# A change to a kernel

A Trainium2 kernel in raw Bass. Each change is traced through the code before it is run; then its result is given, and at the end why.

## The inputs

From the reference program:

~~~python
D_MODEL = 1024
BATCH = 1
SEQ = 256
DEPTH = 2
N_MEM = 256
DN_HEADS = 4
DN_DK = 128
DN_DV = 128
DN_CONV = 4
DN_CHUNK = 64
SWA_HEADS = 8
SWA_KV_HEADS = 2
SWA_DH = 64
WINDOW = 128
XA_HEADS = 4
XA_DH = 128
D_FF = 2816
N_BRANCH = 3
BRANCH_W = 512
DEEPNORM_ALPHA = (2 * DEPTH) ** 0.25
DEEPNORM_BETA = (8 * DEPTH) ** -0.25
LN_EPS = 1e-5
RMS_EPS = 1e-6
NEG_INF = -1e30
IN_SPLITS = (DN_HEADS * DN_DK, DN_HEADS * DN_DK, DN_HEADS * DN_DV, DN_HEADS, DN_HEADS,
             DN_HEADS * DN_DV, SWA_HEADS * SWA_DH, SWA_KV_HEADS * SWA_DH, SWA_KV_HEADS * SWA_DH,
             XA_HEADS * XA_DH, N_BRANCH * D_MODEL)
D_IN = sum(IN_SPLITS)
VALUE_SEGMENTS = (2, 8)
GROUP_WIDTH = D_MODEL // 4
N_GROUPS = 5
MIX_WIDTH = N_GROUPS * GROUP_WIDTH
POOL_WINDOWS = (2, 4, 8, 16)
POOL_CH = GROUP_WIDTH // len(POOL_WINDOWS)
CONV_WIDTH = 31
SHORT_CONV_WIDTH = 3
DIFF_HEADS = 4
DIFF_HEAD_DIM = GROUP_WIDTH // (2 * DIFF_HEADS)
MEM_HEADS = 4
Q_BLOCK = 128
PEER_HEADS = 8
def setup_inputs(seed=0):
    out = dict(first_inputs(seed))
    for name, value in second_inputs(seed + 1).items():
        if name != "x":
            out[name + "_2"] = value
    return out
def setup_inputs(seed=0):
    import zlib
    import numpy as np
    out = dict(_drawn_inputs(seed))
    spreads = {}
    factors = {'mem': 4.434,
     'mem_ln_g': 8.0,
     'mem_ln_b': 8.0,
     'dn_a_log': 2.8,
     'dn_norm_w': 8.0,
     'swa_sinks': 8.0,
     'w_mem_kv': 3.291,
     'conv_ln_g_2': 5.393,
     'conv_ln_b_2': 5.619,
     'diff_qk_norm_2': 5.92,
     'diff_subln_2': 6.026,
     'mem_norm_2': 4.252,
     'mem_qk_norm_2': 4.002,
     'group_norm_2': 2.775,
     'norm_ffn_2': 7.8}
    for name, (base, spread) in spreads.items():
        noise = np.random.default_rng([zlib.crc32(name.encode()), seed]).standard_normal(out[name].shape)
        drawn = base * np.exp(spread * noise) if base else spread * noise
        out[name] = __import__('jax').numpy.asarray(drawn.astype(out[name].dtype))
    for name, factor in factors.items():
        out[name] = (out[name] * factor).astype(out[name].dtype)
    return out
~~~

## The kernel

This version passes the check below. Parts that the changes do not touch are left out, as marked.

~~~python
import math
from contextlib import ExitStack
import numpy as np
import concourse.bass as bass
from concourse import mybir
F32 = mybir.dt.float32
U32 = mybir.dt.uint32
ALU = mybir.AluOpType
ACT = mybir.ActivationFunctionType
AX = mybir.AxisListType
P = 128
D = 1024
KC = D // P
T = 256
TT = T // P
DEPTH = 2
F = 2816
FC = F // P
HEADS = 4
CHUNK = 64
SW_HEADS = 8
# ... lines 22 to 28 left out
RING = 3
BANKS = 3
GU_SLABS = FC
# ... lines 32 to 38 left out
OUT_SLABS = 4
FFN1_AT = (0, 2)
MEM_AT = GU_SLABS + DOWN_SLABS
WIN_AT = MEM_AT + MEM_SLABS
BR_AT = WIN_AT + WIN_SLABS
# ... lines 44 to 49 stand in the diff
V_BANKS = ((2, 0), (1, 0))
assert SLABS % RING == 0
LAST = 3
HALF = 512
W_SLABS = GU_SLABS + DOWN_SLABS
W_X, W_Y = (0, 1, 7), (6, 5, 2)
# ... lines 56 to 63 stand in the diff
CONST_AT = {name: P * i for i, name in enumerate(CONSTS)}
CHUNK_COL = P * len(CONSTS)
CONST_COLS = CHUNK_COL + 2
LN_G, LN_B = 0, 3 * KC
CONV_W = 6 * KC
CONV_TAPS = 4
# ... lines 70 to 75 left out
    def __init__(self, sem, per_layer, before=0):
        self.sem, self.per_layer, self.before = sem, per_layer, before
    def at(self, layer, n):
        return layer * self.per_layer + (self.before + n)
class Steps:
    def __init__(self, eng, sem):
        self.eng, self.sem, self.n = eng, sem, 0
    def did(self, instruction):
        instruction.then_inc(self.sem, 1)
        self.n += 1
    def join(self):
        self.eng.wait_ge(self.sem, self.n)
# ... lines 88 to 90 left out
    def sig(name, per_layer, before=0):
        return Signal(sem(name), per_layer, before)
    def in_turn(name, *counts):
        one, at, all_ = sem(name), 0, sum(counts)
# ... lines 95 to 100 left out
def first_block(nc, stack, bank, x_tok, x_in, x_rows, stream, wba, params, mem_rows, mem_ln, ln_rows, consts):
    sem, sig, in_turn = signals_of(nc, stack)
    with ExitStack() as ctx:
# ... lines 104 to 108 left out
        hid = sb("hid", 24 * T)
        arena = sb("arena", 24 * T)
        ktail = sb("ktail", TT, 2, HEADS, P)
        o_sw = sb("o_sw", HEADS, T)
# ... lines 113 to 120 left out
        mem_n = sb("mem_n", KC, T)
        hidden = hid[:, 0:FC * T].rearrange("p (j t) -> p j t", t=T)
# ... lines 123 to 128 left out
        pad = sb("pad", 3, 2, CONV_TAPS - 1 + T)
        conv = sb("conv", 2, T)
        kT = sb("kT", HEADS, T)
        qT = sb("qT", HEADS, T)
        z = sb("z", HEADS, T)
        xaq = sb("xaq", HEADS, T)
        swq = sb("swq", HEADS, T)
        kz = sb("kz", 2, T)
        vz = sb("vz", TT, 2, P)
        kmem = sb("kmem", HEADS, T)
        vmem = sb("vmem", TT, HEADS * P)
# ... lines 140 to 145 left out
        X = sb("X", TT, HEADS, P)
        Y = sb("Y", TT, HEADS, P)
        Q = sb("Q", TT, HEADS, P)
        qkT = sb("qkT", TT, HEADS, P)
# ... lines 150 to 155 left out
        silu_sb = o_sw
# ... lines 157 to 166 left out
        def by_tile(t):
            return t[:, :, :, :].rearrange("p a h c -> p (a h c)")
        def by_head(t):
            return t[:, :, :].rearrange("p h t -> p (h t)")
        t_space = ((by_tile(dec), by_tile(at_)), (by_tile(lt), by_tile(X)), (by_head(z), by_head(o_xa)))
# ... lines 172 to 186 stand in the diff
        mem_loaded = sem("mem_loaded")
        gb_loaded = sig("gb_loaded", 48)
        slab_loaded = [sig(f"slab_loaded{k}", 16 * (SLABS // RING)) for k in range(RING)]
        slab_done = sig("slab_done", SLABS, RING)
        silu_ready = sig("silu_ready", 2 * FC)
        hid_ready = sig("hid_ready", 2 * FC, BANKS)
        p1_copied = sig("p1_copied", 2 * (FC + 1))
        gu_done = sig("gu_done", 2 * FC)
        gu_summed = sig("gu_summed", 2 * FC)
        t_ready = sig("t_ready", 2 * W_SLABS)
        xs_ready = sig("xs_ready", 8)
        hs_ready = sig("hs_ready", 12)
# ... lines 199 to 202 left out
        z_dve = sig("z_dve", 6, 2)
# ... lines 204 to 207 left out
        x_tok_ready = sig("x_tok_ready", 6)
# ... lines 209 to 250 left out
        def sync(sp, during_last):
            sp.sem_inc(slab_done.sem, RING)
            def fetch(n):
                sp.wait_ge(slab_done.sem, n + 1)
                sp.dma_start(ring[:, n % RING].rearrange("p b n -> p (b n)"),
                             stream[n]).then_inc(slab_loaded[n % RING].sem, 16)
            sp.dma_start(x[:, :, :], x_in).then_inc(x_loaded, 16)
            for n in range(RING):
                fetch(n)
            sp.dma_start(y, mem_rows).then_inc(mem_loaded, 16)
            sp.dma_start(memln[:, :], mem_ln).then_inc(mem_loaded, 16)
            sp.dma_start(cst[:, :], consts).then_inc(in_loaded, 16)
            sp.dma_start(prm_all[:, :, :], params).then_inc(in_loaded, 16)
            sp.dma_start(wba_all[:, :, :], wba).then_inc(in_loaded, 16)
# ... lines 265 to 275 stand in the diff
                pe.wait_ge(slab_loaded[s % RING].sem, slab_loaded[s % RING].at(l, 16 * (s // RING + 1)))
                return ring[:, s % RING]
            def two_tiles(out, w, rhs):
                for half in range(2):
                    for k in range(KC):
                        last = mm(out[:, half * T:half * T + T], w[:, half * KC + k, :], rhs[:, k, :],
                                  start=(k == 0), stop=(k == KC - 1))
                return last
            def x_waits(l, n, tt):
                pe.wait_ge(x_dve.sem, x_dve.at(l, 2 * n + tt + 1))
                pe.wait_ge(x_act.sem, x_act.at(l, 2 * n + tt + 1))
            def to_channels(l, n, tt, src):
                of_memory = l == 0 and n < 0
                b = LN_BANK
                pe.wait_ge(z_dve.sem, z_dve.at(l, 2 * n + tt + 1))
                if not of_memory:
                    pe.wait_ge(z_act.sem, z_act.at(l, 2 * n + tt + 1))
                for c in range(KC):
                    last = nc.tensor.transpose(bank[b + c // 4][:, (c % 4) * P:(c % 4) * P + P],
                                               src[:, tt, c * P:c * P + P], c_("ident"))
                last.then_inc(zT_done.sem, 1)
            def by_rows(l, n, lhs, chunks, at, ready):
# ... lines 298 to 326 left out
                for w in tail[1:]:
# ... lines 328 to 335 stand in the diff
                    last.then_inc(slab_done.sem, 1)
            def ffn_by_seven(l, f, at):
                n, first = 2 * f - 1, l == 0 and f == 0
                def free(j):
                    if j == W_X.index(K_AHEAD_BANK) and not first:
                        pe.wait_ge(mem_evac.sem, mem_evac.at(1, 1 if l == 0 else 2))
                    if j >= BANKS:
                        pe.wait_ge(gu_summed.sem, gu_summed.at(l, f * FC + j - BANKS + 1))
# ... lines 344 to 349 left out
                def both_tiles(j):
                    w, out_x, out_y = ring[:, (at + j) % RING], bank[W_X[j % BANKS]], bank[W_Y[j % BANKS]]
# ... lines 352 to 358 stand in the diff
                        return last
                    def sum_ready(m):
                        if j == 0:
# ... lines 362 to 379 stand in the diff
                first_tile(1)
                if not first:
                    to_channels(l, n, 1, y)
                first_tile(2)
                if not first:
                    x_waits(l, n, 1)
                for j in range(GU_SLABS):
# ... lines 387 to 389 left out
                    if first and j == GU_SLABS // 2:
                        pe.wait_ge(in_loaded, IN_ALL)
                        to_channels(0, -1, 0, y)
# ... lines 393 to 398 stand in the diff
                    pair = ring[:, (at + GU_SLABS + w) % RING].rearrange("p b n -> p (b n)")
                    lo, hi = hidden[:, 2 * w, :], hidden[:, 2 * w + 1, :]
                    if i == 1:
                        lhs, rhs = lo[:, 0:P], pair[:, 0:HALF]
# ... lines 403 to 418 stand in the diff
                rows_ready(0)
                sums_ready(0)
                for i in (3, 2, 6, 7, 4):
                    product(0, i)
                pe.wait_ge(gu_summed.sem, gu_summed.at(l, f * FC + GU_SLABS))
                product(0, 1).then_inc(slab_done.sem, 1)
                product(0, 5)
                for w in range(1, DOWN_SLABS - LAST):
# ... lines 427 to 430 left out
                    product(w, 3).then_inc(slab_done.sem, 1)
# ... lines 432 to 444 left out
                for i in (6, 5, 7, 4):
                    for w in tail:
                        if i == 6 and w == tail[-1]:
                            sums_ready(w)
                        last = product(w, i)
# ... lines 450 to 478 stand in the diff
            for l in range(DEPTH):
                ffn_by_seven(l, 0, FFN1_AT[l])
                if l == 0:
                    for s in range(2):
                        w = slab(l, MEM_AT + s)
                        two_tiles(bank[s], w, mem_n).then_inc(slab_done.sem, 1)
                        if s == 0:
                            x_waits(l, 0, 0)
                            to_channels(l, 0, 1, y)
                    pe.wait_ge(mem_evac.sem, mem_evac.at(l, 1))
                for s in range(2):
                    if l > 0 and s == 1:
                        x_waits(l, 0, 0)
# ... lines 492 to 779 left out
                for r in range(3 * KC):
# ... lines 781 to 783 left out
                    if r % 2 == 0 and use >= BANKS:
                        pe.wait_ge(mg_read.sem, mg_read.at(l, 2 * (use - BANKS) + 2))
                    for k in range(4):
                        last = mm(bank[use % BANKS][:, (r % 2) * T:(r % 2) * T + T], w4[:, 4 * (r % 4) + k, :],
                                  branch[r % 3][:, k, :], start=(k == 0), stop=(k == 3))
                    if r % 4 == 3:
                        last.then_inc(slab_done.sem, 1)
# ... lines 791 to 802 stand in the diff
                step.did(fn(eps[:, 2:3], eps[:, 0:1], ACT.Sqrt))
                step.join()
# ... lines 805 to 812 left out
            def by_channel(l, n, tt, dst, gain, shift):
                act.wait_ge(zT_done.sem, zT_done.at(l, 2 * n + tt + 1))
                for c in range(KC // 2, KC):
                    last = fn(dst[:, c, tt * P:tt * P + P], bank[LN_BANK + 1][:, (c % 4) * P:(c % 4) * P + P], ACT.Identity,
                              bias=shift[:, c:c + 1], scale=gain[:, c:c + 1])
                last.then_inc(x_act.sem, 1)
# ... lines 819 to 821 left out
            def rows_of_gain(l, n):
                act.dma_start(gb, ln_rows[3 * l + n]).then_inc(gb_loaded.sem, 16)
# ... lines 824 to 832 stand in the diff
                            root(0, -1, tt)
# ... lines 834 to 853 stand in the diff
                   ACT.Copy).then_inc(mem_evac.sem, 1)
# ... lines 855 to 858 left out
            for l in range(DEPTH):
# ... lines 860 to 1049 left out
                root_table()
                for tt in range(TT):
                    scaled(l, 1, tt)
# ... lines 1053 to 1062 stand in the diff
                        if tt == 1:
                            next_keys(1)
                        by_channel(l, 2, tt, x, *norm_params(l, 2))
        def vector(dve, step, during_last):
# ... lines 1067 to 1101 left out
            def by_channel(l, n, tt, dst, gain, shift):
                dve.wait_ge(zT_done.sem, zT_done.at(l, 2 * n + tt + 1))
                for c in range(KC // 2):
                    last = v.tensor_scalar(dst[:, c, tt * P:tt * P + P], bank[LN_BANK][:, c * P:c * P + P], gain[:, c:c + 1],
                                           shift[:, c:c + 1], ALU.mult, ALU.add)
                last.then_inc(x_dve.sem, 1)
            def weight_sums(l, f, at, i):
                slab = at + i
                loaded = slab_loaded[slab % RING]
                dve.wait_ge(loaded.sem, loaded.at(l, 16 * (slab // RING + 1)))
                if i >= GU_SLABS + 3:
                    dve.wait_ge(slab_done.sem, slab_done.at(l, slab - 1))
                elif i >= 3:
                    dve.wait_ge(gu_done.sem, gu_done.at(l, f * FC + i - 2))
# ... lines 1116 to 1122 stand in the diff
                step.did(v.tensor_tensor(t2, b22, t1, ALU.subtract))
                step.join()
                v.tensor_tensor(t4, b21, t2, ALU.subtract).then_inc(t_ready.sem, 1)
            def x_sums(l, f):
# ... lines 1127 to 1129 left out
                else:
                    for tt in range(TT):
                        dve.wait_ge(x_dve.sem, x_dve.at(l, 2 * n + tt + 1))
# ... lines 1133 to 1144 stand in the diff
                dve.wait_ge(hid_ready.sem, hid_ready.at(l, f * FC + end))
                a11, a12 = hidden[:, 4 * g:end:2, 0:P], hidden[:, 4 * g + 1:end:2, 0:P]
                a21, a22 = hidden[:, 4 * g:end:2, P:T], hidden[:, 4 * g + 1:end:2, P:T]
                s1, s2, s3, s4 = (hidden_sums(2 * g, q)[:, 0:pairs, :] for q in range(1, 5))
# ... lines 1149 to 1153 left out
                v.tensor_tensor(s4, a12, s2, ALU.subtract).then_inc(hs_ready.sem, 1)
            def ffn_by_seven(l, f, at):
                if l == 0 and f == 0:
                    weight_sums(l, f, at, 0)
# ... lines 1158 to 1164 stand in the diff
                    step.did(v.tensor_tensor(r[:, 0:8:4, :], r[:, 7, :].unsqueeze(1).broadcast_to([P, 2, P]),
                                             pairs(out_x[:, P:3 * P]), ALU.add))
# ... lines 1167 to 1170 left out
                    step.did(v.tensor_tensor(r[:, 3, :], r[:, 6, :], out_y[:, 0:P], ALU.add))
                    v.tensor_tensor(r[:, 1:3, :], r[:, 5:7, :], pairs(out_y[:, 2 * P:4 * P]), ALU.add).then_inc(gu_summed.sem, 1)
                    weight_sums(l, f, at, j + 2)
# ... lines 1174 to 1186 stand in the diff
                if not (l == 0 and n == 0):
                    dve.wait_ge(x_tok_ready.sem, x_tok_ready.at(l, 2 * n))
                def part(of, tt, half):
                    return of[:, tt, half * HALF:half * HALF + HALF]
# ... lines 1191 to 1215 left out
                done(6)
# ... lines 1217 to 1223 stand in the diff
                half_sums(1, 0)
# ... lines 1225 to 1231 stand in the diff
                shift = prm_all[:, l, LN_B + n * KC:LN_B + n * KC + KC]
# ... lines 1233 to 1251 stand in the diff
                row = x_tok[:, tt, 0:HALF]
# ... lines 1253 to 1264 stand in the diff
                    for tt in range(TT):
# ... lines 1266 to 1273 left out
            dve.sem_inc(hid_ready.sem, BANKS)
# ... lines 1275 to 1281 left out
            for l in range(DEPTH):
# ... lines 1283 to 1523 left out
                for r in range(3 * KC):
# ... lines 1525 to 1530 left out
                    if n > 0:
# ... lines 1532 to 1535 left out
                            step.join()
# ... lines 1537 to 1550 stand in the diff
                for n in range(3):
                    pool.wait_ge(gb_loaded.sem, gb_loaded.at(l, 16 * (n + 1)))
                    for tt in range(TT):
                        pool.wait_ge(z_dve.sem, z_dve.at(l, 2 * n + tt + 1))
                        pool.wait_ge(z_act.sem, z_act.at(l, 2 * n + tt + 1))
                        final = l == DEPTH - 1 and n == 2
# ... lines 1557 to 1560 left out
                        g.tensor_tensor(row, row, gb[:, 1, part], ALU.add).then_inc(rows_by_pool if final else x_tok_ready.sem, 1)
    return sync, tensor, scalar, vector, gpsimd, rows_by_dve, rows_by_pool, cst
GROUP = 256
GT = GROUP // P
N_GROUPS = 5
EPS2 = 1e-6
POOL_EDGE = 8
TAPS = 31
FIRST_TAPS = 16
S_TAPS = 3
DF_HEADS, DF_DH = 4, 32
MA_HEADS, MA_DH = 4, 64
# ... lines 1573 to 1584 left out
SLABS2 = S_WQ + PEER_HEADS
# ... lines 1586 to 1592 stand in the diff
SLOT_AT = (0, 1, 2, 3, 4, 6, 7, 5)
# ... lines 1594 to 1628 left out
def second_block(nc, stack, bank, x_tok, stream, params, mem_rows, consts, keys, ffn_rows, peer_uv, out, rows_by_dve, rows_by_pool,
                 first_ident):
    sem, sig, in_turn = signals_of(nc, stack, "b_")
    with ExitStack() as ctx:
# ... lines 1633 to 1636 left out
        arena = sb("arena2", 68 * T + 3 * edged)
# ... lines 1638 to 1664 left out
        memh = sb("memh", KC, T)
# ... lines 1666 to 1685 left out
        dvz = sb("dvz", TT, DF_HEADS, P)
        mvz = sb("mvz", TT, MA_HEADS, P)
        pp = sb("pp", GT, POOL_EDGE + T + POOL_EDGE)
        cpad = sb("cpad", GT, TAPS - 1 + T)
        spad = sb("spad", GT, S_TAPS - 1 + T)
# ... lines 1691 to 1711 left out
        mem_scaled = sem("mem_scaled")
        mem_t = sem("mem_t")
        mem_copied = sem("mem_copied")
        slab_loaded = [sem(f"slab_loaded{k}") for k in range(RING2)]
        slab_done = sig("slab_done", SLABS2, RING2)
# ... lines 1717 to 1787 left out
        def sync(sp):
            for n in range(RING2, DEPTH * SLABS2):
                if n % SLABS2 == S_DQ:
                    sp.wait_ge(u_used.sem, u_used.at(n // SLABS2 - 1, GATHERS - 2))
                fetch(sp, n)
                if n % SLABS2 == S_OUT:
                    l = n // SLABS2
                    sp.wait_ge(slab_done.sem, slab_done.at(l, S_DV + 1))
                    sp.dma_start(wq0.rearrange("p b n -> p (b n)"),
                                 stream[l * (SLABS2 + 1) + QUERY0_SLAB]).then_inc(wq0_loaded, 16)
            for tt in range(TT):
                for half in range(2):
                    sp.wait_ge(x_done.sem, x_done.at(DEPTH - 1, 2 * tt + half + 1))
                    part = slice(half * HALF, half * HALF + HALF)
# ... lines 1802 to 1817 stand in the diff
            def slab(l, s):
                n = l * SLABS2 + s
                pe.wait_ge(slab_loaded[n % RING2], 16 * (n // RING2 + 1))
                return ring[:, n % RING2]
            def to_channels(l, n, tt):
                b = t_banks(l, n, tt)
                if n == 0:
                    pe.wait_ge(xz_dve.sem, xz_dve.at(l, tt + 1))
                    pe.wait_ge(xz_act.sem, xz_act.at(l, tt + 1))
                else:
                    pe.wait_ge(tok_ready.sem, tok_ready.at(l, tt + 1))
                for c in range(KC):
                    last = tr(bank[b[c // 4]][:, (c % 4) * P:(c % 4) * P + P], tok[:, tt, c * P:c * P + P], c_("ident"))
                last.then_inc(t_done.sem, 1)
# ... lines 1832 to 1834 left out
            def two_tiles(out_, w, rhs):
                for half in range(2):
                    for k in range(KC):
                        last = mm(out_[:, half * T:half * T + T], w[:, half * KC + k, :], rhs[:, k, :],
                                  start=(k == 0), stop=(k == KC - 1))
                return last
# ... lines 1841 to 2119 left out
        def mem_scalar(act, step, j):
            fn = nc.scalar.activation
            if j == MEM2_AT:
# ... lines 2123 to 2127 left out
                for tt in range(TT):
                    step.did(fn(ss[:, tt, 1:2], ss[:, tt, 0:1], ACT.Ln, bias=eps[:, 0:1], scale=1.0 / D))
# ... lines 2130 to 2142 stand in the diff
            for c in chunks:
                last = nc.scalar.activation(memg[:, c, :], memh[:, c, :], ACT.Copy, scale=prm[:, M_MEM + c:M_MEM + c + 1])
            if c == KC - 1:
                last.then_inc(memg_ready.sem, 1)
        def scalar(act, step):
# ... lines 2148 to 2159 left out
            def root_table():
                step.did(fn(eps[:, 2:3], eps[:, 0:1], ACT.Sqrt))
                step.join()
# ... lines 2163 to 2165 left out
            def by_channel(l, n, tt):
                act.wait_ge(t_done.sem, t_done.at(l, 2 * n + tt + 1))
                b = t_banks(l, n, tt)[1]
                if n == 0:
                    for c in range(4, KC):
                        last = fn(xn[:, c, tt * P:tt * P + P], bank[b][:, (c - 4) * P:(c - 4) * P + P], ACT.Copy,
                                  scale=prm[:, M_NORM + c:M_NORM + c + 1])
                else:
                    last = fn(xn[:, 4:8, tt * P:tt * P + P], bank[b][:, :].rearrange("p (c t) -> p c t", c=4), ACT.Copy)
                last.then_inc(xn_act.sem, 1)
            for l in range(DEPTH):
# ... lines 2177 to 2343 left out
                if l < DEPTH - 1:
                    root_table()
# ... lines 2346 to 2365 stand in the diff
            def over_root(l, n, tt):
# ... lines 2367 to 2369 left out
                if n == 0:
                    v.tensor_scalar(tok[:, tt, 0:HALF], x_tok[:, tt, 0:HALF], ss[:, tt, 2:3], None, ALU.mult).then_inc(xz_dve.sem, 1)
                else:
                    stt(tok[:, tt, :], x_tok[:, tt, :], ss[:, tt, 2:3], gffn, ALU.mult, ALU.mult).then_inc(tok_ready.sem, 1)
            def by_channel(l, n, tt):
                dve.wait_ge(t_done.sem, t_done.at(l, 2 * n + tt + 1))
                b = t_banks(l, n, tt)[0]
                if n == 0:
                    for c in range(4):
                        last = v.tensor_scalar(xn[:, c, tt * P:tt * P + P], bank[b][:, c * P:c * P + P],
                                               prm[:, M_NORM + c:M_NORM + c + 1], None, ALU.mult)
                else:
                    last = v.tensor_copy(xn[:, 0:4, tt * P:tt * P + P], bank[b][:, :].rearrange("p (c t) -> p c t", c=4))
                last.then_inc(xn_dve.sem, 1)
# ... lines 2384 to 2609 left out
                def product(n):
                    tt, k, slot = n // TOPK % TT, n % TOPK, n % SLOTS
                    loaded = row_loaded[slot]
                    dve.wait_ge(loaded.sem, loaded.at(l, 16 * (n // SLOTS + 1)))
                    u = row_slot(n)[:, 0:D]
                    v.tensor_tensor_reduce(u, u, tok[:, tt, :], 1.0, 0.0, ALU.mult, ALU.add,
                                           dots[:, tt, k:k + 1]).then_inc(u_used.sem, 1)
# ... lines 2617 to 2709 left out
        for at, name in ((FFN1_AT[l], "ffn1"), (FFN2_AT[l], "ffn2")):
# ... lines 2711 to 2767 left out
    def two_tiles(w):
        return tiles_of(w).transpose(1, 0, 2, 3).reshape(P, BLOCKS, P)
# ... lines 2770 to 2774 left out
        at = {S_POOL: 0, S_CONV: 256, S_GATE: 512, S_DQ: 768, S_DK: 1024, S_H: 1536, S_BG: 1792, S_CG: 2048, S_UM: 2304}
# ... lines 2776 to 2789 left out
        for at, name in ((M_NORM, "norm_mix_2"), (M_MEM, "mem_norm_2"), (M_PSCALE, "pool_scale_2"),
                         (M_CG, "conv_ln_g_2"), (M_CB, "conv_ln_b_2"), (M_GROUP, "group_norm_2")):
            cols = by_partition(a[name][l])
            o[:, at:at + cols.shape[1]] = cols
        for at, name, taps in ((M_DW, "conv_dw_2", TAPS), (M_SW, "sconv_w_2", S_TAPS)):
            o[:, at:at + GT * taps] = np.asarray(a[name][l]).reshape(taps, GT, P).transpose(2, 1, 0).reshape(P, GT * taps)
        for at, g in ((M_DQ, a["diff_qk_norm_2"][l][0]), (M_DK, a["diff_qk_norm_2"][l][1]), (M_SUB, a["diff_subln_2"][l]),
                      (M_MQ, a["mem_qk_norm_2"][l][0]), (M_MK, a["mem_qk_norm_2"][l][1])):
# ... lines 2798 to 2816 left out
        half = [np.minimum(t + w // 2, T) - np.maximum(t - w // 2, 0) for w in (2 << (2 * i), 4 << (2 * i))]
# ... lines 2818 to 2831 left out
        bank = [ctx.enter_context(nc.psum_tensor(f"bank{i}", [P, 512], F32)) for i in range(8)]
# ... lines 2833 to 2839 left out
        act_step, dve_step, pool_step = (ctx.enter_context(nc.semaphore(n)) for n in ("act_step", "dve_step", "pool_step"))
# ... lines 2841 to 2875 left out
~~~

## The check

Each version is built for the chip and then run in the instruction-level simulator with its race detector on. The run must end, and the outputs must be finite and agree with the reference within bounds. A version can fail by a data race, a semaphore race, a deadlock, NaN or inf, wrong values, a read of memory that it has not written, or a refusal by the build. The simulator fills memory that was never written with NaN and refuses most reads of bytes that still belong to an earlier tile.

## Change 1, to the kernel above

~~~diff
--- before.py
+++ after.py
@@ -44,6 +44,8 @@
 OUT_AT = BR_AT + BR_SLABS
 FFN2_AT = (OUT_AT + OUT_SLABS + 1, OUT_AT + OUT_SLABS)
 MEM_STATS_AT, GB_AT = 4, 12
+EARLY_AFTER = (6, 7) + tuple(range(GU_SLABS + 3, GU_SLABS + 8))
+EARLY_IN_GU = 2
 SLABS = OUT_AT + OUT_SLABS + GU_SLABS + DOWN_SLABS
 K_AHEAD_AT = (OUT_AT + OUT_SLABS, SLABS + 1)
 K_AHEAD_BANK = 7
@@ -56,8 +58,8 @@
 W_ACC = {1: 0, 2: 1, 6: 3, 3: 4, 5: 6, 7: 5, 4: 2}
 LN_BANK = 3
 ACC_AT = (0, 7, 10)
-def seven_products(l, f):
-    return l < DEPTH - 1 or f == 0
+def last_stage(l, f):
+    return l == DEPTH - 1 and f == 1
 LEVELS = (1, 2, 4, 8, 16, 32)
 CONSTS = ["ident", "ones", "mean_dv", "cum", "same_chunk", "chunk0", "chunk1", "decay_bias"]
 CONSTS += [f"level{b}" for b in LEVELS] + ["sw_first", "sw_prev", "sw_own"]
@@ -172,15 +174,36 @@
         x_space = (by_tile(Y), by_tile(Q))
         h_space = (by_tile(qkT), by_tile(kbe), by_tile(vb), by_tile(qdec), by_head(xaq), by_head(swq))
         r_space = (by_head(kT), by_head(qT))
-        p1_sum, u2_sum, u3_sum = (arena[:, n * T:n * T + HALF] for n in (16, 18, 20))
-        def weight_sum(i, q):
-            return t_space[i % 3][(q - 1) // 2][:, (q - 1) % 2 * HALF:(q - 1) % 2 * HALF + HALF]
-        def x_sum(q):
-            return x_space[(q - 1) // 2][:, (q - 1) % 2 * HALF:(q - 1) % 2 * HALF + HALF].rearrange("p (k t) -> p k t", t=P)
+        p_space = tuple(arena[:, n * T:n * T + HALF] for n in (16, 18, 20))
+        flat_x = x[:, :, :].rearrange("p c t -> p (c t)")
+        flat_mem = mem_n[:, :, :].rearrange("p c t -> p (c t)")
+        last_gu_space = ((by_head(kT), by_head(qT)), (by_head(xaq), by_head(swq)))
+        last_down_space = ((by_tile(Q)[:, 0:HALF], by_tile(Q)[:, HALF:D], by_tile(qkT)[:, 0:HALF], flat_mem[:, 0:HALF]),
+                           tuple(arena[:, n * T:n * T + HALF] for n in (16, 18, 20, 22)),
+                           tuple(flat_x[:, n * HALF:n * HALF + HALF] for n in range(4)))
+        last_x_space = (by_head(z), pad[:, :, :, :].rearrange("p a b t -> p (a b t)"))
+        last_h_space = (hid[:, FC * T:FC * T + HALF], by_head(o_sw)[:, 0:HALF], by_head(o_sw)[:, HALF:D])
+        last_r_space = (by_head(kmem), vmem[:, :, :].rearrange("p a n -> p (a n)"))
+        last_p_space = tuple(hid[:, n * HALF:n * HALF + HALF] for n in range(3))
+        def weight_sum(s, i, q):
+            if last_stage(*s) and i >= GU_SLABS:
+                return last_down_space[(i - GU_SLABS) % 3][q - 1]
+            space = last_gu_space[i % 2] if last_stage(*s) else t_space[i % 3]
+            return space[(q - 1) // 2][:, (q - 1) % 2 * HALF:(q - 1) % 2 * HALF + HALF]
+        def x_sum(s, q):
+            space = last_x_space if last_stage(*s) else x_space
+            return space[(q - 1) // 2][:, (q - 1) % 2 * HALF:(q - 1) % 2 * HALF + HALF].rearrange("p (k t) -> p k t", t=P)
         def hidden_sums(pair, q):
             return h_space[pair // 2].rearrange("p (a q t) -> p a q t", a=2, q=4)[:, :, q - 1, :]
-        def outputs_of(j):
-            return r_space[j % 2].rearrange("p (b t) -> p b t", t=P)
+        def hidden_sum(s, pair, q):
+            if last_stage(*s):
+                return last_h_space[pair % 3][:, (q - 1) * P:q * P]
+            return hidden_sums(pair, q)[:, pair % 2, :]
+        def outputs_of(s, j):
+            space = last_r_space if last_stage(*s) else r_space
+            return space[j % 2].rearrange("p (b t) -> p b t", t=P)
+        def product_sums(s):
+            return last_p_space if last_stage(*s) else p_space
         in_loaded = sem("in_loaded")
         IN_ALL = 64
         x_loaded = sem("x_loaded")
@@ -265,11 +288,14 @@
             sp.dma_start(x_tok[:, :, :], x_rows).then_inc(in_loaded, 16)
             for n in range(RING, DEPTH * SLABS):
                 fetch(n)
-                early = n - ((DEPTH - 1) * SLABS + FFN2_AT[DEPTH - 1] + 6)
-                if 0 <= early < EARLY_LOADS:
-                    if early == 0:
+                early = n - ((DEPTH - 1) * SLABS + FFN2_AT[DEPTH - 1])
+                if early in EARLY_AFTER:
+                    i = EARLY_AFTER.index(early)
+                    if i == 0:
                         sp.wait_ge(slab_done.sem, slab_done.at(DEPTH - 1, FFN2_AT[DEPTH - 1]))
-                    during_last(sp, early)
+                    if i == EARLY_IN_GU:
+                        sp.wait_ge(hid_ready.sem, hid_ready.at(DEPTH - 1, 2 * FC))
+                    during_last(sp, i)
         def tensor(pe, during_last):
             mm = nc.tensor.matmul
             def slab(l, s):
@@ -328,8 +354,7 @@
                     for r in range(2):
                         last = part(w, r, 1, 0)
                 last.then_inc(acc_done.sem, 1)
-                if l < DEPTH - 1 or n < 2:
-                    to_channels(l, n, 0, y)
+                to_channels(l, n, 0, y)
                 for w in tail[1:]:
                     for r in range(2):
                         last = part(w, r, 1, 1)
@@ -352,7 +377,7 @@
                     free(j)
                     pe.wait_ge(t_ready.sem, t_ready.at(l, f * W_SLABS + j + 1))
                     def t_of(q):
-                        return weight_sum(j, q).rearrange("p (k n) -> p k n", n=P)
+                        return weight_sum((l, f), j, q).rearrange("p (k n) -> p k n", n=P)
                     def product(out, weights, rhs):
                         for k in range(KC // 2):
                             last = mm(out, weights[:, k, :], rhs[:, k, :], start=(k == 0), stop=(k == KC // 2 - 1))
@@ -362,18 +387,18 @@
                             pe.wait_ge(xs_ready.sem, xs_ready.at(l, 4 * f + m))
                     def of_slab():
                         sum_ready(4)
-                        return product(out_y[:, 2 * P:3 * P], w[:, 3 * KC // 2:2 * KC, :], x_sum(4))
+                        return product(out_y[:, 2 * P:3 * P], w[:, 3 * KC // 2:2 * KC, :], x_sum((l, f), 4))
                     if j > 0:
                         of_slab().then_inc(slab_done.sem, 1)
                     product(out_y[:, 3 * P:4 * P], t_of(4), x[:, KC // 2:KC, P:T])
                     sum_ready(1)
-                    product(out_y[:, P:2 * P], t_of(3), x_sum(3))
+                    product(out_y[:, P:2 * P], t_of(3), x_sum((l, f), 3))
                     sum_ready(2)
-                    product(out_y[:, 0:P], t_of(1), x_sum(1))
+                    product(out_y[:, 0:P], t_of(1), x_sum((l, f), 1))
                     sum_ready(3)
                     if j == 0:
                         of_slab().then_inc(slab_done.sem, 1)
-                    product(out_x[:, 2 * P:3 * P], t_of(2), x_sum(2)).then_inc(gu_done.sem, 1)
+                    product(out_x[:, 2 * P:3 * P], t_of(2), x_sum((l, f), 2)).then_inc(gu_done.sem, 1)
                 if not first:
                     x_waits(l, n, 0)
                 first_tile(0)
@@ -393,6 +418,8 @@
                     if first and j == GU_SLABS // 2 + 1:
                         x_waits(0, -1, 0)
                         to_channels(0, -1, 1, y)
+                    if last_stage(l, f):
+                        during_last(pe, j)
                 if first:
                     x_waits(0, -1, 1)
                 def product(w, i):
@@ -403,16 +430,16 @@
                     elif i == 2:
                         lhs, rhs = hi[:, 0:P], pair[:, D:D + HALF]
                     elif i == 3:
-                        lhs, rhs = hidden_sums(w, 4)[:, w % 2, :], pair[:, D + HALF:2 * D]
+                        lhs, rhs = hidden_sum((l, f), w, 4), pair[:, D + HALF:2 * D]
                     elif i == 4:
-                        lhs, rhs = hi[:, P:T], weight_sum(GU_SLABS + w, 4)
+                        lhs, rhs = hi[:, P:T], weight_sum((l, f), GU_SLABS + w, 4)
                     else:
                         q = {5: 1, 6: 2, 7: 3}[i]
-                        lhs, rhs = hidden_sums(w, q)[:, w % 2, :], weight_sum(GU_SLABS + w, q)
+                        lhs, rhs = hidden_sum((l, f), w, q), weight_sum((l, f), GU_SLABS + w, q)
                     return mm(bank[W_ACC[i]][:, :], lhs, rhs, start=(w == 0), stop=(w == DOWN_SLABS - 1))
                 def rows_ready(w):
                     slab(l, at + GU_SLABS + w)
-                    pe.wait_ge(hs_ready.sem, hs_ready.at(l, 6 * f + w // 2 + 1))
+                    pe.wait_ge(hs_ready.sem, hs_ready.at(l, 6 * f + (w if last_stage(l, f) else w // 2) + 1))
                 def sums_ready(w):
                     pe.wait_ge(t_ready.sem, t_ready.at(l, f * W_SLABS + GU_SLABS + w + 1))
                 pe.wait_ge(gu_summed.sem, gu_summed.at(l, f * FC + GU_SLABS - 1))
@@ -450,29 +477,10 @@
                         if i == 5 and w == tail[0]:
                             last.then_inc(slab_done.sem, 1)
                     last.then_inc(acc_done.sem, 1)
-                to_channels(l, 2 * f, 0, y)
-            def ffn(l, f, at):
-                for j in range(GU_SLABS):
-                    w = slab(l, at + j)
-                    out = bank[j % BANKS]
-                    if j > 0:
-                        pe.wait_ge(hid_ready.sem, hid_ready.at(l, f * FC + j - BANKS + 1))
-                        two_tiles(out, w, x).then_inc(slab_done.sem, 1)
-                    else:
-                        n = 2 * f - 1
-                        for tt in range(TT):
-                            if tt == 1:
-                                to_channels(l, n, 1, y)
-                            x_waits(l, n, tt)
-                            for half in range(2):
-                                for k in range(KC):
-                                    last = mm(out[:, half * T + tt * P:half * T + tt * P + P], w[:, half * KC + k, :],
-                                              x[:, k, tt * P:tt * P + P], start=(k == 0), stop=(k == KC - 1))
-                        last.then_inc(slab_done.sem, 1)
-                    during_last(pe, j)
-                def ready(k):
-                    pe.wait_ge(hid_ready.sem, hid_ready.at(l, f * FC + k + 1))
-                by_rows(l, 2 * f, hidden, FC, at + GU_SLABS, ready)
+                if last_stage(l, f):
+                    pe.wait_ge(z_dve.sem, z_dve.at(l, 2 * 2 + 1))
+                else:
+                    to_channels(l, 2 * f, 0, y)
             def next_keys(s):
                 two_tiles(bank[K_AHEAD_BANK], slab(0, K_AHEAD_AT[s]), mem_n).then_inc(slab_done.sem, 1)
             pe.wait_ge(x_loaded, 16)
@@ -791,12 +799,11 @@
                 def merged_ready(k):
                     pe.wait_ge(mg_ready.sem, mg_ready.at(l, k + 1))
                 by_rows(l, 1, merged, KC, OUT_AT, merged_ready)
-                if seven_products(l, 1):
+                if l < DEPTH - 1:
                     next_keys(0)
-                    ffn_by_seven(l, 1, FFN2_AT[l])
+                ffn_by_seven(l, 1, FFN2_AT[l])
+                if l < DEPTH - 1:
                     next_keys(1)
-                else:
-                    ffn(l, 1, FFN2_AT[l])
         def scalar(act, step, during_last):
             fn = nc.scalar.activation
             def root_table():
@@ -824,9 +831,9 @@
             def ffn_by_seven(l, f, at):
                 for j in range(GU_SLABS):
                     act.wait_ge(gu_done.sem, gu_done.at(l, f * FC + j + 1))
-                    fn(outputs_of(j)[:, 7, :], bank[W_X[j % BANKS]][:, 0:P], ACT.Copy).then_inc(p1_copied.sem, 1)
+                    fn(outputs_of((l, f), j)[:, 7, :], bank[W_X[j % BANKS]][:, 0:P], ACT.Copy).then_inc(p1_copied.sem, 1)
                     act.wait_ge(gu_summed.sem, gu_summed.at(l, f * FC + j + 1))
-                    fn(silu_sb[:, j % BANKS, :].rearrange("p (a t) -> p a t", a=TT), outputs_of(j)[:, 0:4:2, :],
+                    fn(silu_sb[:, j % BANKS, :].rearrange("p (a t) -> p a t", a=TT), outputs_of((l, f), j)[:, 0:4:2, :],
                        ACT.Silu).then_inc(silu_ready.sem, 1)
                     if l == 0 and f == 0 and j == MEM_STATS_AT:
                         for tt in range(TT):
@@ -834,20 +841,13 @@
                     if l == 0 and f == 0 and 0 <= j - GU_SLABS // 2 < TT:
                         act.wait_ge(mem_loaded, 32)
                         by_channel(0, -1, j - GU_SLABS // 2, mem_n, memln[:, 0:KC], memln[:, KC:2 * KC])
+                    if last_stage(l, f):
+                        during_last(act, j)
                     if j == GB_AT:
                         act.wait_ge(x_tok_ready.sem, x_tok_ready.at(l, 4 * f))
                         rows_of_gain(l, 2 * f)
                 act.wait_ge(acc_done.sem, acc_done.at(l, ACC_AT[2 * f] + 1))
-                fn(p1_sum, bank[W_ACC[1]][:, :], ACT.Copy).then_inc(p1_copied.sem, 1)
-                root_table()
-            def ffn(l, f, at):
-                for j in range(GU_SLABS):
-                    act.wait_ge(slab_done.sem, slab_done.at(l, at + j + 1))
-                    fn(silu_sb[:, j % BANKS, :], bank[j % BANKS][:, 0:T], ACT.Silu).then_inc(silu_ready.sem, 1)
-                    during_last(act, j)
-                    if j == GB_AT:
-                        act.wait_ge(x_tok_ready.sem, x_tok_ready.at(l, 4 * f))
-                        rows_of_gain(l, 2 * f)
+                fn(product_sums((l, f))[0], bank[W_ACC[1]][:, :], ACT.Copy).then_inc(p1_copied.sem, 1)
                 root_table()
             def keys_of(s, b):
                 fn(kmem[:, 2 * s:2 * s + 2, :].rearrange("p h t -> p (h t)"), bank[b][:, :],
@@ -1053,10 +1053,7 @@
                     if l < DEPTH - 1 and tt == 1:
                         next_keys(0)
                     by_channel(l, 1, tt, x, *norm_params(l, 1))
-                if seven_products(l, 1):
-                    ffn_by_seven(l, 1, FFN2_AT[l])
-                else:
-                    ffn(l, 1, FFN2_AT[l])
+                ffn_by_seven(l, 1, FFN2_AT[l])
                 for tt in range(TT):
                     scaled(l, 2, tt)
                     if l < DEPTH - 1:
@@ -1116,7 +1113,7 @@
                 w = ring[:, slab % RING].rearrange("p b n -> p (b n)")
                 b11, b_1, b_2, b22 = (w[:, n * HALF:n * HALF + HALF] for n in range(4))
                 b12, b21 = (b_2, b_1) if i < GU_SLABS else (b_1, b_2)
-                t1, t2, t3, t4 = (weight_sum(i, q) for q in range(1, 5))
+                t1, t2, t3, t4 = (weight_sum((l, f), i, q) for q in range(1, 5))
                 step.did(v.tensor_tensor(t1, b12, b11, ALU.subtract))
                 step.did(v.tensor_tensor(t3, b22, b12, ALU.subtract))
                 dve.wait_ge(step.sem, step.n - 1)
@@ -1133,12 +1130,26 @@
                         dve.wait_ge(x_act.sem, x_act.at(l, 2 * n + tt + 1))
                 a11, a12 = x[:, 0:KC // 2, 0:P], x[:, KC // 2:KC, 0:P]
                 a21, a22 = x[:, 0:KC // 2, P:T], x[:, KC // 2:KC, P:T]
-                v.tensor_tensor(x_sum(3), a11, a21, ALU.subtract).then_inc(xs_ready.sem, 1)
-                v.tensor_tensor(x_sum(1), a21, a22, ALU.add).then_inc(xs_ready.sem, 1)
+                s1, s2, s3, s4 = (x_sum((l, f), q) for q in range(1, 5))
+                v.tensor_tensor(s3, a11, a21, ALU.subtract).then_inc(xs_ready.sem, 1)
+                v.tensor_tensor(s1, a21, a22, ALU.add).then_inc(xs_ready.sem, 1)
                 dve.wait_ge(xs_ready.sem, xs_ready.at(l, 4 * f + 2))
-                v.tensor_tensor(x_sum(2), x_sum(1), a11, ALU.subtract).then_inc(xs_ready.sem, 1)
+                v.tensor_tensor(s2, s1, a11, ALU.subtract).then_inc(xs_ready.sem, 1)
                 dve.wait_ge(xs_ready.sem, xs_ready.at(l, 4 * f + 3))
-                v.tensor_tensor(x_sum(4), a12, x_sum(2), ALU.subtract).then_inc(xs_ready.sem, 1)
+                v.tensor_tensor(s4, a12, s2, ALU.subtract).then_inc(xs_ready.sem, 1)
+            def one_pair_sums(l, f, w):
+                dve.wait_ge(hid_ready.sem, hid_ready.at(l, f * FC + (2 if w == 0 else FC)))
+                if w >= 3:
+                    dve.wait_ge(slab_done.sem, slab_done.at(l, FFN2_AT[l] + GU_SLABS + w - 1))
+                a11, a12 = hidden[:, 2 * w, 0:P], hidden[:, 2 * w + 1, 0:P]
+                a21, a22 = hidden[:, 2 * w, P:T], hidden[:, 2 * w + 1, P:T]
+                s1, s2, s3, s4 = (hidden_sum((l, f), w, q) for q in range(1, 5))
+                step.did(v.tensor_tensor(s1, a21, a22, ALU.add))
+                step.did(v.tensor_tensor(s3, a11, a21, ALU.subtract))
+                dve.wait_ge(step.sem, step.n - 1)
+                step.did(v.tensor_tensor(s2, s1, a11, ALU.subtract))
+                step.join()
+                v.tensor_tensor(s4, a12, s2, ALU.subtract).then_inc(hs_ready.sem, 1)
             def pair_sums(l, f, g):
                 end = min(4 * g + 4, FC)
                 pairs = (end - 4 * g) // 2
@@ -1158,7 +1169,7 @@
                 x_sums(l, f)
                 weight_sums(l, f, at, 1)
                 for j in range(GU_SLABS):
-                    r, out_x, out_y = outputs_of(j), bank[W_X[j % BANKS]], bank[W_Y[j % BANKS]]
+                    r, out_x, out_y = outputs_of((l, f), j), bank[W_X[j % BANKS]], bank[W_Y[j % BANKS]]
                     def pairs(b):
                         return b.rearrange("p (a t) -> p a t", a=2)
                     dve.wait_ge(p1_copied.sem, p1_copied.at(l, f * (FC + 1) + j + 1))
@@ -1174,13 +1185,23 @@
                     dve.wait_ge(silu_ready.sem, silu_ready.at(l, f * FC + j + 1))
                     v.scalar_tensor_tensor(pairs(hidden[:, j, :]), pairs(silu_sb[:, j % BANKS, :]), 0.5, r[:, 1:4:2, :], ALU.mult,
                                            ALU.mult).then_inc(hid_ready.sem, 1)
-                    if j % 4 == 3 or j == GU_SLABS - 1:
+                    if last_stage(l, f):
+                        if j == 3:
+                            one_pair_sums(l, f, 0)
+                        during_last(dve, j)
+                    elif j % 4 == 3 or j == GU_SLABS - 1:
                         pair_sums(l, f, j // 4)
                     if l == 0 and f == 0:
                         memory_norm(j)
+                if last_stage(l, f):
+                    one_pair_sums(l, f, 1)
                 for i in range(GU_SLABS + 2, W_SLABS):
+                    if last_stage(l, f):
+                        one_pair_sums(l, f, i - GU_SLABS)
                     weight_sums(l, f, at, i)
             def norm_by_seven(l, n, before_last=None):
+                final = last_stage(l, n // 2)
+                p1_sum, u2_sum, u3_sum = product_sums((l, n // 2))
                 dve.wait_ge(in_loaded, IN_ALL)
                 gain = prm_all[:, l, LN_G + n * KC:LN_G + n * KC + KC]
                 shift = prm_all[:, l, LN_B + n * KC:LN_B + n * KC + KC]
@@ -1217,7 +1238,10 @@
                 step.did(v.tensor_tensor(u3_sum, u2_sum, acc(7), ALU.add))
                 plus(1, 1, u3_sum)
                 half_sums(1, 1)
-                by_channel(l, n, 0, x, gain, shift)
+                if final:
+                    last_rows(0)
+                else:
+                    by_channel(l, n, 0, x, gain, shift)
                 done(7)
                 from_x(1, 0, acc(4))
                 plus(1, 0, u3_sum)
@@ -1225,7 +1249,10 @@
                 scale_tile(l, n, 1)
                 if before_last is not None:
                     before_last()
-                by_channel(l, n, 1, x, gain, shift)
+                if final:
+                    last_rows(1)
+                else:
+                    by_channel(l, n, 1, x, gain, shift)
             def norm(l, n, end, before_last=None):
                 dve.wait_ge(in_loaded, IN_ALL)
                 gain = prm_all[:, l, LN_G + n * KC:LN_G + n * KC + KC]
@@ -1233,19 +1260,13 @@
                 residual(l, n, 0, 0, end)
                 residual(l, n, 0, 1, end)
                 scale_tile(l, n, 0)
-                if l == DEPTH - 1 and n == 2:
-                    last_rows(0)
                 residual(l, n, 1, 0, end)
-                if l < DEPTH - 1 or n < 2:
-                    by_channel(l, n, 0, x, gain, shift)
+                by_channel(l, n, 0, x, gain, shift)
                 residual(l, n, 1, 1, end)
                 scale_tile(l, n, 1)
                 if before_last is not None:
                     before_last()
-                if l < DEPTH - 1 or n < 2:
-                    by_channel(l, n, 1, x, gain, shift)
-                else:
-                    last_rows(1)
+                by_channel(l, n, 1, x, gain, shift)
             def last_rows(tt):
                 dve.wait_ge(gb_loaded.sem, gb_loaded.at(DEPTH - 1, 48))
                 dve.wait_ge(z_dve.sem, z_dve.at(DEPTH - 1, 4 + tt + 1))
@@ -1253,12 +1274,6 @@
                 step.did(v.tensor_tensor(row, y[:, tt, 0:HALF], gb[:, 0, 0:HALF], ALU.mult))
                 step.join()
                 v.tensor_tensor(row, row, gb[:, 1, 0:HALF], ALU.add).then_inc(rows_by_dve, 1)
-            def ffn(l, f, at):
-                for j in range(GU_SLABS):
-                    dve.wait_ge(silu_ready.sem, silu_ready.at(l, f * FC + j + 1))
-                    v.scalar_tensor_tensor(hidden[:, j, :], silu_sb[:, j % BANKS, :], 0.5, bank[j % BANKS][:, T:2 * T], ALU.mult,
-                                           ALU.mult).then_inc(hid_ready.sem, 1)
-                    during_last(dve, j)
             def memory_norm(j):
                 if j == MEM_STATS_AT:
                     dve.wait_ge(mem_loaded, 32)
@@ -1537,14 +1552,9 @@
                         else:
                             last.then_inc(mg_ready.sem, 1)
                             dve.wait_ge(mg_ready.sem, mg_ready.at(l, j + 1))
-                if seven_products(l, 1):
-                    norm(l, 1, OUT_AT + OUT_SLABS, lambda: weight_sums(l, 1, FFN2_AT[l], 0))
-                    ffn_by_seven(l, 1, FFN2_AT[l])
-                    norm_by_seven(l, 2, lambda: weight_sums(l + 1, 0, FFN1_AT[l + 1], 0))
-                else:
-                    norm(l, 1, OUT_AT + OUT_SLABS)
-                    ffn(l, 1, FFN2_AT[l])
-                    norm(l, 2, SLABS)
+                norm(l, 1, OUT_AT + OUT_SLABS, lambda: weight_sums(l, 1, FFN2_AT[l], 0))
+                ffn_by_seven(l, 1, FFN2_AT[l])
+                norm_by_seven(l, 2, (lambda: weight_sums(l + 1, 0, FFN1_AT[l + 1], 0)) if l < DEPTH - 1 else None)
         def gpsimd(pool, step):
             g = nc.gpsimd
             for l in range(DEPTH):
@@ -1586,7 +1596,6 @@
 QUERY0_SLAB = SLABS2
 RING2 = 4
 MEM2_AT, MEM2_T_AT = 10, 12
-EARLY_LOADS = 3 + RING2
 PER_HEAD = TT * TOPK
 GATHERS = PEER_HEADS * PER_HEAD
 SLOTS = 8
@@ -1802,16 +1811,17 @@
                     sp.dma_start(out[tt, :, part], x_tok[:, tt, part]).then_inc(stored, 16)
             sp.wait_ge(stored, 16 * 2 * TT)
         def mem_tensor(pe, j):
-            if j != MEM2_T_AT:
-                if j == GU_SLABS - 1:
-                    pe.wait_ge(mem_copied, 2)
-                return
-            pe.wait_ge(mem_scaled, TT)
-            for tt in range(TT):
+            tt = j - MEM2_T_AT
+            if 0 <= tt < TT:
+                pe.wait_ge(mem_scaled, tt + 1)
+                if tt > 0:
+                    pe.wait_ge(mem_copied, 2 * tt)
                 for c in range(KC):
-                    last = nc.tensor.transpose(bank[3 + 2 * tt + c // 4][:, (c % 4) * P:(c % 4) * P + P],
+                    last = nc.tensor.transpose(bank[3 + c // 4][:, (c % 4) * P:(c % 4) * P + P],
                                                tok[:, tt, c * P:c * P + P], first_ident)
                 last.then_inc(mem_t, 1)
+            if j == GU_SLABS - 1:
+                pe.wait_ge(mem_copied, 2 * TT)
         def tensor(pe):
             mm = nc.tensor.matmul
             tr = nc.tensor.transpose
@@ -2130,13 +2140,12 @@
                 step.join()
                 for tt in range(TT):
                     fn(ss[:, tt, 2:3], ss[:, tt, 1:2], ACT.Exp, scale=-0.5).then_inc(mem_std, 1)
-            if j == MEM2_T_AT:
-                for tt in range(TT):
-                    act.wait_ge(mem_t, tt + 1)
-                    last = fn(memh[:, 4:8, tt * P:tt * P + P], bank[4 + 2 * tt][:, :].rearrange("p (c t) -> p c t", c=4), ACT.Copy)
-                last.then_inc(mem_copied, 1)
+            tt = j - MEM2_T_AT
+            if 0 <= tt < TT:
+                act.wait_ge(mem_t, tt + 1)
+                fn(memh[:, 4:8, tt * P:tt * P + P], bank[4][:, :].rearrange("p (c t) -> p c t", c=4), ACT.Copy).then_inc(mem_copied, 1)
             if j == MEM2_T_AT + 3:
-                act.wait_ge(mem_copied, 2)
+                act.wait_ge(mem_copied, 2 * TT)
                 act.wait_ge(prm_loaded.sem, prm_loaded.at(0, 16))
                 memory_gain(act, range(KC))
         def memory_gain(act, chunks):
@@ -2346,20 +2355,20 @@
                     by_channel(l + 1, 0, 0)
         def mem_vector(dve, step, j):
             v = nc.vector
-            if j == MEM2_AT - 2:
-                for zero in (cpad, spad, pp, dvz, mvz):
-                    v.memset(zero[:], 0.0)
+            zeros = (cpad, spad, pp, dvz, mvz)
+            if 0 <= j - MEM2_AT + len(zeros) < len(zeros):
+                v.memset(zeros[j - MEM2_AT + len(zeros)][:], 0.0)
+            if j == MEM2_AT - 1:
                 v.memset(eps[:, 1:2], 0.0)
                 v.memset(eps[:, 0:1], EPS2).then_inc(zeroed, 1)
-            if j == MEM2_AT:
+            if j == MEM2_AT + 1:
                 for tt in range(TT):
                     dve.wait_ge(mem_std, tt + 1)
                     v.tensor_scalar(tok[:, tt, :], tok[:, tt, :], ss[:, tt, 2:3], None, ALU.mult).then_inc(mem_scaled, 1)
-            if j == MEM2_T_AT:
-                for tt in range(TT):
-                    dve.wait_ge(mem_t, tt + 1)
-                    last = v.tensor_copy(memh[:, 0:4, tt * P:tt * P + P], bank[3 + 2 * tt][:, :].rearrange("p (c t) -> p c t", c=4))
-                last.then_inc(mem_copied, 1)
+            tt = j - MEM2_T_AT
+            if 0 <= tt < TT:
+                dve.wait_ge(mem_t, tt + 1)
+                v.tensor_copy(memh[:, 0:4, tt * P:tt * P + P], bank[3][:, :].rearrange("p (c t) -> p c t", c=4)).then_inc(mem_copied, 1)
         def vector(dve, step):
             v = nc.vector
             stt = v.scalar_tensor_tensor
~~~

### Trace

1. The diff in order.
- New constants `EARLY_AFTER` (6, 7, 25..29) and `EARLY_IN_GU = 2`; `last_stage` replaces `seven_products`.
- SBUF aliases for the last stage: `last_gu_space` (kT, qT, xaq, swq), `last_down_space` (Q, qkT, mem_n, arena 16T..24T, x), `last_x_space` (z, pad), `last_h_space` (hid 22T..24T, o_sw), `last_r_space` (kmem, vmem), `last_p_space` (hid 0..1535).
- sync: early loads re-timed on slab_done and hid_ready.
- PE: `ffn` removed; `ffn_by_seven` also runs for l=1, f=1; `rows_ready` counts per pair; a z_dve wait replaces the final transposes.
- ACT and DVE: `ffn` removed, `during_last` moved into the seven-product loops; `one_pair_sums` added; `norm_by_seven` gains `final`.
- Second block: memory transposes use banks 3 and 4 only, one tile at j=12 and one at j=13; mem_copied reaches 4; the memsets spread over j=5..9.

2. Constants. F=2816 gives FC=22=GU_SLABS. Product tables and `pair` take two rows per down slab, so DOWN_SLABS is 11, and the last FFN ends 33 slabs after its start. `EARLY_AFTER` has 7 entries, the same as the former 3+RING2, and 29 < 33, so every entry is reached.

3. Is the weight layout right for seven products? The old `two_tiles` read `w[:, half*KC+k]`; `weight_sums` takes quarters of 512, so b11 is half 0 with k 0..3, b_1 is half 0 with k 4..7 = b21, and b_2 = b12. `b12, b21 = (b_2, b_1)` for gate/up matches. The layer-0 ffn2 slabs used this path already, and the printed host loop covers both layers alike.

4. Gate/up weight sums now have two slots rather than three. For i the slot was last read by product i-2, but the explicit wait is `gu_done.at(l, f*FC+i-2)`, which proves only product i-3. Is slot i%2 overwritten early? `weight_sums(l, f, at, j+2)` follows DVE's wait on `p1_copied ... j+1`, and ACT copies only after `gu_done.at(l, f*FC+j+1)`. With i=j+2, product i-2 is finished. For i=2: j=0, gu_done 1, so t(0) is free. The last inc of each tile sits on the `t_of(2)` product, after t4, t3 and t1, and TensorE matmuls complete in program order. So the chain covers i=21 too.

5. Down sums. i=22 (at j=20) writes Q, qkT and mem_n; i=23 writes arena 16T..24T; neither is a GU operand. i=24 writes x, which the GU products read: its wait is gu_done at f*FC+22, all GU products. Closed. For i=25 the wait is slab_done through down slab 1, so slab 0's products are complete.

6. Hidden sums. Pair 0 writes hid 22T..24T at j=3 after hid_ready for rows 0 and 1, outside hidden's 0..22T. Pair 1 writes o_sw 0..511, which is silu slots 0 and 1. It waits for hid_ready f*FC+22, so every silu read has finished. Pair 3 reuses slot 0 after `slab_done.at(l, ... + w - 1)`, i.e. down slab 1 finished at `product(1, 3)`, after all products of slab 0. Chains s1→s2→s4 have step waits between them, and a semaphore is one of the cures that the Trainium skill's Vector engine page gives for same-engine reads after writes.

7. hs_ready. Layer 1, f=0 gives 6 incs; f=1 gives 11, waited for as 6+w+1, up to 17. Layer 1 is last, so the 12 per layer is not exceeded into another use.

8. Does the tail deadlock? `one_pair_sums(10)` waits for nine finished down slabs; `rows_ready(10)` on PE now needs that sum. The ordinary loop gives eight incs (slabs 0..7), so the ninth must come before `rows_ready(10)`. `weight_sums(10)` waits for the same count, and `sums_ready(tail[-1])` stands at i=6, before the printed inc at i=5, so the ninth inc is in lines 432 to 444, before i=6. Whether it precedes `rows_ready(10)` is in those left-out lines. A w-outer tail is safe; an i-outer tail that calls `rows_ready` for all three first would hang. This stays open.

9. p sums. ACT writes hid 0..511 (pair 0) after acc_done; pairs 0..2 were multiplied before the tail, and DVE's pair sums for them preceded those products. u2 and u3 take pairs 1 and 2 likewise. Safe.

10. PSUM in the GU loop. W_X and W_Y use 0, 1, 7, 6, 5, 2; memory transposes use 3 and 4. `x_waits(l, n, 1)` precedes the loop, so the norm's reads of 3 and 4 are over. Tile 1 waits for `mem_copied` 2, both copies of tile 0. At j=21 PE waits for 4 before W_ACC uses banks 3 and 4. Could 2 be met by other incs? Tile 1's copies need mem_t 2, which follows, so no.

11. Cross-engine order of the memory work. DVE j=9 raises zeroed; ACT j=10 computes the deviation; DVE j=11 scales tok; PE j=12 transposes; ACT and DVE j=12 copy. DVE's gu_summed for j precedes its `during_last`, so PE's `free(j+3)` is not starved. No cycle there.

12. Early loads. Loads 0 and 1 come after fetches 6 and 7; from load 2 there is a wait for all hidden rows. ACT at j=15 waits for `prm_loaded`; if the params were load 2 or later, hid_ready would need ACT's later silu and this would hang. The order inside `during_last` is left out; `EARLY_IN_GU = 2` fits memory rows and params as the two. Fetch 25 itself needs down slab 0 done, so the hid_ready wait adds no new cycle.

13. Overlap of the second block's tiles with the new aliases cannot be formed: the allocations between are left out. The new aliases avoid dec, at_, lt, X and Y, and the later ring loads wait for hid_ready. Shapes: z 1024, pad 1554, kmem and vmem 1024 columns each; all slices fit.

14. Norm. `last_rows(tt)` waits for gb 48 and z_dve; ACT's `rows_of_gain(l, 4//2)` at j=12 supplies gb. PE leaves after z_dve tile 0 while DVE still reads acc 7 (bank 5) and acc 4 (bank 2). The second block's first PE banks are left out, so that also stays open; its x transposes need xz_dve, which follows the whole norm on DVE.

15. Weighing. All printed reuse closes. Open points are the tail order (hang), the early-load order (hang) and the bank or tile overlap after the z_dve wait (race). The riskiest new access is the two-slot weight sum, closed by `dve.wait_ge(p1_copied.sem, ...)`. The forecast is a pass, with a deadlock in the tail the likeliest failure.

Verdict before the run: it passes the check (chance of passing: 64 in 100).

### Result

The version passed the check. It also gave the right result on a Trainium2 chip.

## Why change 1 passed

A near version failed with a data race:

~~~text
RaceCondition: Single-core race (core 0)
WRITE(o_sw) without proper synchronization with prior op READ(o_sw) which is DVE instruction #1629, but this WRITE is only synchronized with DVE instructions through #1627.
Prior Instruction I-14886 : DVE TensorScalarPtr wait:S[silu_ready]>=88 out=[dt.float32@hid_set+5376:[[6144, 128], [1, 256]]] in=[dt.float32@o_sw_set:[[1024, 128], [1, 256]], 0.5, dt.float32@vmem_set+128:[[1024, 128], [256, 2], [1, 128]]] op0=AluOpType.mult reverse0=False op1=AluOpType.mult reverse1=False apply_transpose=False is_tensor_scalar_addr=False is_scalar_tensor_tensor=True is_tensor_tensor_scan=False negate_second_output=False  update:S[hid_ready]++1
[cut]
~~~

From that version to this one:

~~~diff
--- before.py
+++ after.py
@@ -1139,5 +1139,5 @@
                 v.tensor_tensor(s4, a12, s2, ALU.subtract).then_inc(xs_ready.sem, 1)
             def one_pair_sums(l, f, w):
-                dve.wait_ge(hid_ready.sem, hid_ready.at(l, f * FC + 2 * w + 2))
+                dve.wait_ge(hid_ready.sem, hid_ready.at(l, f * FC + (2 if w == 0 else FC)))
                 if w >= 3:
                     dve.wait_ge(slab_done.sem, slab_done.at(l, FFN2_AT[l] + GU_SLABS + w - 1))
~~~

The place that the near version tests is `o_sw`, which holds both the silu slots (`silu_sb = o_sw`, slot `j % BANKS`) and, in the last stage, the sums of pairs 1 and 2 and of the later pairs that reuse their space (`pair % 3`). `one_pair_sums(l, f, 1)` runs right after the gate/up loop and writes columns 0 to 511, slots 0 and 1. Row j=21 reads slot 0 (21 % 3 = 0).

This version makes every pair but 0 wait for `hid_ready` at `f * FC + FC`, all 22 rows. That increment sits on the reading instruction, so the write follows the read.

The near version waited for `2 * w + 2`, which is 4 rows for w=1. Its message names the read: `silu_ready` >= 88 = 44 + 22 + 22 and output offset 5376 = 21 * 256, hence row 21, DVE instruction #1629, while the write is ordered only through #1627. The message does not print the writer; it is likely pair 1's first sum.

The deciding rule comes from the message: two instructions on one engine, here VectorE, a read and then an overwrite, need synchronization between them, here a semaphore wait. The Trainium skill's Vector engine page states this only for read-after-write. The kernel before the change kept its hidden sums out of `o_sw` (`h_space`). The near version on a chip: not run.

The trace in hindsight. The forecast was right. Step 6 decided it: it named the overlap of pair 1 with silu slots 0 and 1 and closed it with the `hid_ready` wait for 22 rows, the line in which the near version differs. The result settles the open doubts of step 8 (tail order), step 12 (order inside `during_last`), step 13 (tile overlap) and step 14 (banks after the `z_dve` wait) for the simulator, with no fault. Those four rested partly on left-out lines. In step 14 the scaling of tile 0 is not printed, but none of the printed lines from `done(6)` to `by_channel(l, n, 0, x, gain, shift)` scales it, so it comes before them and DVE does still read acc 7 after tile 0's `z_dve`. Step 15 ranked the two-slot weight sum as the riskiest access; the near version shows that one wrong count at the `o_sw` reuse is enough for a race, and it does not test the weight sums.

To carry over. When a change places new data in a buffer that the same VectorE loop still reads, check that the wait before the first overwrite covers the last reader, as the wait for its own increment does here, not merely the inputs of the new instruction.
